# A change to a kernel

A Trainium2 kernel in raw Bass. Each change is traced through the code before it is run; then its result is given, and at the end why.

## The inputs

From the reference program:

~~~python
D_MODEL = 1024
BATCH = 1
SEQ = 512
DEPTH = 2
DEC_BATCH = 8
DEC_SEQ = 8
PAST_LEN = 4096
PAGE_SIZE = 128
EXPAND = 2
D_MIX = EXPAND * D_MODEL
D_SSD = D_MIX // 2
D_RET = D_MIX // 4
D_POOL = D_MIX // 4
SSD_HEAD_DIM = 64
SSD_HEADS = D_SSD // SSD_HEAD_DIM
SSD_GROUPS = 2
SSD_HPG = SSD_HEADS // SSD_GROUPS
SSD_STATE = 128
CONV_WIDTH = 4
CONV_DIM = D_SSD + 2 * SSD_GROUPS * SSD_STATE
SSD_CHUNK = 128
RET_HEADS = 8
RET_HEAD_DIM = D_RET // RET_HEADS
RET_CHUNK = 128
ROPE_BASE = 10000.0
POOL_WINDOWS = (2, 4, 8, 16)
POOL_GROUPS = len(POOL_WINDOWS)
POOL_GROUP_DIM = D_POOL // POOL_GROUPS
POOL_BUF = max(POOL_WINDOWS) - 1
EPS = 1e-6
IN_SIZES = (D_SSD, CONV_DIM, SSD_HEADS, D_RET, D_RET, D_RET, D_RET, D_POOL, D_POOL)
D_IN_PROJ = sum(IN_SIZES)
kernel_name = "hymba_style_ssd_retention_pool_decoder_step"
_drawn_inputs = setup_inputs
def setup_inputs(seed: int = 0) -> dict:
    key = jax.random.key(seed)
    ks = jax.random.split(key, 20)
    f32 = jnp.float32
    nrm = lambda k, s: jax.random.normal(k, s, f32)
    x_prompt = nrm(ks[0], (BATCH, SEQ, D_MODEL))
    x_sample = nrm(ks[1], (DEC_BATCH, DEC_SEQ, D_MODEL))
    state_ssm = 0.1 * nrm(ks[2], (DEPTH, DEC_BATCH, SSD_HEADS, SSD_HEAD_DIM, SSD_STATE))
    state_conv = nrm(ks[3], (DEPTH, DEC_BATCH, CONV_WIDTH - 1, CONV_DIM))
    state_ret = 0.1 * nrm(ks[4], (DEPTH, DEC_BATCH, RET_HEADS, RET_HEAD_DIM, RET_HEAD_DIM))
    state_pool = nrm(ks[5], (DEPTH, DEC_BATCH, POOL_BUF, D_POOL))
    norm_w = 1.0 + 0.02 * nrm(ks[6], (DEPTH, D_MODEL))
    w_in = nrm(ks[7], (DEPTH, D_MODEL, D_IN_PROJ)) * D_MODEL ** -0.5
    conv_w = nrm(ks[8], (DEPTH, CONV_WIDTH, CONV_DIM)) * CONV_WIDTH ** -0.5
    conv_b = 0.02 * nrm(ks[9], (DEPTH, CONV_DIM))
    dt0 = jnp.exp(jax.random.uniform(ks[10], (DEPTH, SSD_HEADS), f32, math.log(1e-3), math.log(1e-1)))
    dt_bias = dt0 + jnp.log(-jnp.expm1(-dt0))
    a_log = jnp.log(jax.random.uniform(ks[11], (DEPTH, SSD_HEADS), f32, 1.0, 16.0))
    d_skip = 1.0 + 0.1 * nrm(ks[12], (DEPTH, SSD_HEADS))
    ssd_norm_w = 1.0 + 0.02 * nrm(ks[13], (DEPTH, D_SSD))
    ret_norm_w = 1.0 + 0.02 * nrm(ks[14], (DEPTH, D_RET))
    pool_w = nrm(ks[15], (DEPTH, POOL_GROUPS, POOL_GROUP_DIM, POOL_GROUP_DIM)) * POOL_GROUP_DIM ** -0.5
    pool_scale = 1.0 + 0.1 * nrm(ks[16], (DEPTH, D_POOL))
    w_out = nrm(ks[17], (DEPTH, D_MIX, D_MODEL)) * D_MIX ** -0.5
    final_norm_w = 1.0 + 0.02 * nrm(ks[18], (D_MODEL,))
    return {"x_prompt": x_prompt, "x_sample": x_sample,
            "state_ssm": state_ssm, "state_conv": state_conv, "state_ret": state_ret, "state_pool": state_pool,
            "norm_w": norm_w, "w_in": w_in, "conv_w": conv_w, "conv_b": conv_b,
            "dt_bias": dt_bias, "a_log": a_log, "d_skip": d_skip,
            "ssd_norm_w": ssd_norm_w, "ret_norm_w": ret_norm_w,
            "pool_w": pool_w, "pool_scale": pool_scale, "w_out": w_out, "final_norm_w": final_norm_w}
def setup_inputs(seed=0):
    import zlib
    import numpy as np
    out = dict(_drawn_inputs(seed))
    spreads = {}
    factors = {'ssd_norm_w': 3.532, 'ret_norm_w': 22.563, 'final_norm_w': 8.461, 'pool_scale': 5.128}
    for name, (base, spread) in spreads.items():
        noise = np.random.default_rng([zlib.crc32(name.encode()), seed]).standard_normal(out[name].shape)
        drawn = base * np.exp(spread * noise) if base else spread * noise
        out[name] = __import__('jax').numpy.asarray(drawn.astype(out[name].dtype))
    for name, factor in factors.items():
        out[name] = (out[name] * factor).astype(out[name].dtype)
    return out
~~~

## The kernel

This version passes the check below. Parts that the changes do not touch are left out, as marked.

~~~python
from contextlib import ExitStack
import numpy as np
import concourse.bass as bass
from concourse import mybir
F32 = mybir.dt.float32
F32R = mybir.dt.float32r
ALU = mybir.AluOpType
ACT = mybir.ActivationFunctionType
P = 128
DEPTH = 2
D_MODEL = 1024
SEQ = 512
NB, NT = 8, 8
SMP = NB * NT
TOK = SEQ + SMP
HALF = TOK // 2
KT = D_MODEL // P
# ... lines 18 to 35 left out
U_POOL = U_CONV + CONV_CHUNKS
U_GRET = U_POOL + 4
U_GPOOL = U_GRET + RP
U_Z = U_GPOOL + 4
U_OUT = U_Z + PAIRS
LAG = 4
# ... lines 42 to 48 stand in the diff
Y_AT = {0: (0, 1, 2), 1: (3, 4, 5), 2: (6, 7)}
RAW = 2
STRIPS = 4
def seq_of(q, i):
    return 4 * (i % 2) + 2 * (i // 2) + q
RET_SEQ_OF = [n // 2 + NB // 2 * (n % 2) for n in range(NB)]
# ... lines 55 to 76 left out
def table_places():
    at, n = {}, 0
    for name, w in (("ident", P), ("blk", P), ("causal", P), ("smask", SMP), ("bmask", 2), ("bpair", NB // 2),
                    ("cos", TOK), ("sin", TOK), ("dmask", RH * CH),
                    ("inner", RP * CH), ("edec", RH), ("sedec", RH),
                    ("cdec", RP), ("scdec", RP), ("cnt", 4 * 16), ("fnw", KT)):
        at[name] = (n, w)
# ... lines 84 to 88 left out
        self.eng, self.chain, self.of, self.n, self.last = eng, chain, of, 0, None
    def go(self, ins, signal=None, n=None, layer=None):
        if signal is None:
            self.n += 1
            signal, n = self.chain, self.n
        else:
            signal, n = self.of(signal, n, layer)
        ins.then_inc(signal, 1)
        self.last = (signal, n)
    def settle(self):
        if self.last is not None:
            self.eng.wait_ge(*self.last)
            self.last = None
# ... lines 102 to 105 left out
def trunk(nc: bass.Bass, a):
    with ExitStack() as ctx:
# ... lines 108 to 119 left out
        def sem(name, per_layer=0):
            s = ctx.enter_context(nc.semaphore(name))
            each[s.num] = per_layer
            return s
        def counted(now):
            def of(signal, n, layer=None):
                return signal, n + each[signal.num] * (now() if layer is None else layer)
            return of
        hin = place("hin", [P, 2, KT, TOK], F32R)
        w_raw = place("w_raw", [P, RAW, KT, P])
# ... lines 130 to 132 left out
        mix = place("mix", [P, 2, 2, 4, TOK], F32R)
# ... lines 134 to 147 left out
        xbc_two = place("xbc", [P, CONV_CHUNKS, TOK + SMP])
        xbc = xbc_two[:, :, 0:TOK]
        qk_at = top[0]
        qk = place("qk", [P, 2 * RP, TOK])
        x = place("x", [P, KT, TOK], at=qk_at)
        vT = place("vT", [P, RP, TOK])
# ... lines 154 to 157 left out
        tmp = place("tmp", [P, 2, TOK])
        two_at = top[0]
        ssq = place("ssq", [P, TOK])
        rstd = place("rstd", [P, TOK])
# ... lines 162 to 170 left out
        stk = place("stacked", [96, TOK])
# ... lines 172 to 183 left out
        cum = stk[0:HEADS, 0:TOK]
        ret_sq = (tmp[:, 0, :], tmp[:, 1, :], xbc[:, 8, :], xbc[:, 9, :])
        rstds = (rstd[:, :], ssq[:, :])
        sq_hi = [place(f"branch_square_high_{g}", [P, TOK], F32R, at=xbc_at + 4 * (TOK + SMP) * (8 + g))[:, :]
                 for g in range(GROUPS)]
        sq_lo = [place(f"branch_square_low_{g}", [P, TOK], F32R, at=(halo_at, cvt_at)[g])[:, :] for g in range(GROUPS)]
        z_gate = [halo[:, 0, 0:TOK], halo[:, 1, 0:TOK], cvt[:, 0, 0:TOK], cvt[:, 1, 0:TOK]]
# ... lines 191 to 198 left out
        kwm = [place("k_to_end_seq_0", [P, RP * P], at=masked)[0:SMP, :],
               place("k_to_end_seq_1", [P, RP * P], at=rw + 4 * 3072)[0:SMP, :],
               stk[0:SMP, 0:RP * P], ssq[0:SMP, 0:RP * P]]
        ones_ = place("ones", [P, P])
        ones = ones_[:, :]
        acc = ctx.enter_context(nc.psum_tensor("acc", [P, 2, 2, 512], F32))
        mb = ctx.enter_context(nc.psum_tensor("misc", [P, 4, 512], F32))
# ... lines 206 to 209 left out
        def acc_of(unit):
            return acc[:, unit % 2, :, 0:HALF]
        def halves(ap):
            return ap.rearrange("p (a n) -> p a n", a=2)
        def cols(t):
            return slice(t * CH, t * CH + (CH if t < TILES - 1 else SMP))
        def rows(t):
            return CH if t < TILES - 1 else SMP
        def cols_twice(t):
            return slice(t * CH, (t + 1) * CH)
        def strip(i):
            return slice(32 * i, 32 * (i + 1))
# ... lines 222 to 229 left out
        s_x = [sem(f"x_loaded_{i}") for i in range(4)]
# ... lines 231 to 233 left out
        w0_in = sem("first_w_part_loaded")
        w0_hi = sem("first_w_part_high")
        w0_lo = sem("first_w_part_split")
        w_hid = sem("w_high", UNITS)
        w_split = sem("w_split", UNITS)
        proj = sem("projected", UNITS)
# ... lines 240 to 246 stand in the diff
        p_lo = sem("raw_h_split", KT)
        h_full = sem("h_scaled", KT)
        h_hi = sem("h_high", KT)
        h_lo = sem("h_split", KT)
        dt_s1 = sem("dt_exp", 1)
# ... lines 252 to 329 left out
        p_half = sem("last_units_projected")
        x_half = sem("last_chunks_updated")
        sq_half = sem("last_chunks_squared")
        add_half = sem("last_squares_added")
        sum_half = sem("last_norm_sum")
        x_weighted = sem("final_weights_in")
# ... lines 336 to 341 stand in the diff
        def raw_h(part, j):
            return mix[:, j // 4, part, j % 4, :]
        block = ctx.enter_context(nc.Block())
        @block.sync
        def _(sp):
            l = 0
            of = counted(lambda: l)
            def load(unit):
                sp.dma_start(w_raw[:, unit % RAW, :, :], a["w"][unit]).then_inc(s_raw[unit % RAW], 16)
            def spread(t):
# ... lines 352 to 354 left out
                if t < TILES - 1:
                    src = a["cum"][0:HEADS * SEQ].rearrange("(t n) -> t n", t=4)[t:t + 1, :]
                    sp.dma_start(decay[:, t % 2, :, :].rearrange("p h n -> p (h n)"),
                                 src.to_broadcast([P, HEADS * CH])).then_inc(done, 16)
                else:
                    src = a["cum"][HEADS * SEQ:].rearrange("(o h n) -> o h n", o=1, h=HEADS)
                    sp.dma_start(decay[:, t % 2, :, 0:SMP], src.to_broadcast([P, HEADS, SMP])).then_inc(done, 16)
# ... lines 362 to 364 left out
            def beside(l, s):
# ... lines 366 to 374 left out
                if s == 8:
# ... lines 376 to 378 left out
                    sp.dma_start(a["cum"][HEADS * SEQ:].rearrange("(h n) -> h n", h=HEADS),
                                 cum[:, SEQ:TOK]).then_inc(cum_out, 16)
                if s == 9:
# ... lines 382 to 384 left out
                    for e in range(2):
                        sp.dma_start(ecs[e * HD:(e + 1) * HD, :, :], by_head[e:e + 1].to_broadcast([HD, PAIRS, SMP]))\
                          .then_inc(ecs_in, 16)
                if s == S_RST - 1:
                    sp.wait_ge(*of(r_s, TILES - 1))
                    for e in range(2):
                        r = slice(e * HD, (e + 1) * HD)
# ... lines 392 to 426 left out
                        for i in range(4):
                            sp.wait_ge(*of(x_out[i], 16, l - 1))
                    for i in range(4):
                        sp.dma_start(x[:, 2 * i:2 * i + 2, :], a["x" if l == 0 else "x_kept"][:, 2 * i:2 * i + 2, :])\
                          .then_inc(x_back[i], 16)
# ... lines 432 to 444 stand in the diff
            for l in range(DEPTH):
                if l:
                    sp.wait_ge(*of(y_lo, KT, l - 1))
                    sp.wait_ge(*of(pool_mm, 4, l - 1))
                sp.dma_start(hvec[:, :], a["hvec"][l]).then_inc(s_par, 16)
# ... lines 450 to 463 left out
                        sp.dma_start(wdt_all[:, :], a["wdt"][l + 1]).then_inc(dt_in, 16)
                    if l + 1 < DEPTH and u in (UNITS - 4, UNITS - 2):
                        keep((u - UNITS + 4) // 2)
                    if l and u in (0, 2):
                        keep(2 + u // 2)
# ... lines 469 to 475 stand in the diff
        def _(pe):
            l = 0
            of = counted(lambda: l)
            def operands(u, k, c):
                if u < EARLY:
# ... lines 481 to 484 left out
            def products(u, half, k):
                unit = whole(l, u)
                out = acc_of(unit)[:, half, :]
                hi, lo = operands(u, k, slice(half * HALF, (half + 1) * HALF))
# ... lines 489 to 492 left out
            def dt_parts(first, end):
                for half in range(2):
                    for k in range(first, end):
                        if half == 0 and l:
                            pe.wait_ge(*of(x_new, OUT_CHUNKS + k + 1, l - 1))
                        elif half == 0 and k % 2 == 0:
                            pe.wait_ge(*of(s_x[k // 2], 16))
                        r = strip(k % 4)
                        mm = pe.matmul(mb[r, half, 0:HALF], wdt[:, k, :], halves(x[:, k, :])[:, half, :],
# ... lines 502 to 504 left out
            def dt_folded():
                pe.wait_ge(*of(dt_part_ok, 1))
                for half in range(2):
                    mm = pe.matmul(mb[0:HEADS, half, 0:HALF], fold, halves(cvt[:, 0, 0:TOK])[:, half, :],
                                   start=True, stop=True)
                mm.then_inc(dt_fold, 1)
            def project_first():
                pe.wait_ge(*of(dt_w_ok, 1))
                dt_parts(0, 2)
                for step in range(KT + LAG):
# ... lines 515 to 519 left out
                    for u, k in ((1, step - LAG), (0, step)):
# ... lines 521 to 526 left out
                        elif k == (0 if u else KT // 2):
# ... lines 528 to 545 left out
            def project(u, between=None, at=KT - 1, then=None, then_at=KT):
                pe.wait_ge(*of(w_split, u + 1))
                o = u - U_OUT
                if u == 1:
                    pe.wait_ge(*of(x_new, 2 * OUT_CHUNKS, l - 1))
                elif o < 2:
                    pe.wait_ge(*of(evac, u - 1))
                else:
                    pe.wait_ge(*of(x_new, o - 1))
                for half in range(2):
                    for k in range(KT):
                        if half == 0 and u == EARLY:
                            pe.wait_ge(*of(h_lo, k + 1))
                        if half == 0 and o == 0:
                            pe.wait_ge(*of(mix_lo, k + 1))
                        if half == 0 and o == OUT_CHUNKS:
                            pe.wait_ge(*of(y_lo, k + 1))
                        mm = products(u, half, k)
                        if half * KT + k == at and between is not None:
                            between()
                        if half * KT + k == then_at and then is not None:
                            then()
# ... lines 568 to 573 stand in the diff
                pe.wait_ge(*of(sqd, KT, at))
                for half in range(2):
                    mm = pe.matmul(mb[:, 2 + half, 0:HALF], ones, halves(last)[:, half, :], start=False, stop=True)
                mm.then_inc(nsum, 1)
            def ssd_turn(t):
                n = rows(t)
# ... lines 580 to 593 left out
            def ssd_y(t):
# ... lines 595 to 605 left out
                for j in range(PAIRS):
# ... lines 607 to 610 left out
                    for e in range(2):
                        h = 2 * j + e
                        r = slice(e * HD, (e + 1) * HD)
# ... lines 614 to 647 left out
            def ret_turn(t):
# ... lines 649 to 656 left out
                for j in range(RP):
                    for e in range(2):
                        r = slice(e * HD, (e + 1) * HD)
# ... lines 660 to 666 left out
            def ret_y(t):
# ... lines 668 to 671 left out
                for j in range(RP):
                    dst = mb[:, 0, j * P:j * P + n]
                    halves_of = [(slice(e * HD, (e + 1) * HD), slice(j * P + e * HD, j * P + (e + 1) * HD))
# ... lines 675 to 683 left out
                if t < TILES - 1:
                    for j in range(RP):
                        for e in range(2):
                            r = slice(e * HD, (e + 1) * HD)
                            c = slice(j * P + e * HD, j * P + (e + 1) * HD)
                            mm = pe.matmul(mb[r, 1, j * HD:(j + 1) * HD], kw[:, c], vtok[:, c], start=True, stop=True)
                    mm.then_inc(r_S, 1)
            def ret_inter(part):
                pe.wait_ge(*of(r0_in, 16))
                for n in range(STRIPS * part, STRIPS * (part + 1)):
                    b = RET_SEQ_OF[n]
                    for j in range(RP):
                        for e in range(2):
                            r = slice(e * HD, (e + 1) * HD)
# ... lines 698 to 702 left out
            def ret_sums(q):
# ... lines 704 to 709 left out
                for j in range(RP):
                    for e in range(2):
                        r = slice(e * HD, (e + 1) * HD)
                        c = slice(j * P + e * HD, j * P + (e + 1) * HD)
# ... lines 714 to 717 left out
            def ret_norm_sum(i):
# ... lines 719 to 723 left out
                for half in range(2):
                    mm = pe.matmul(mb[:, 2 * (i % 2) + half, 0:HALF], blk, halves(ret_sq[i])[:, half, :],
                                   start=True, stop=True)
                mm.then_inc(b_sum, 1)
            def ssd_norm_sum(g):
                pe.wait_ge(*of(b_lo, g + 1))
                pe.wait_ge(*of(b_ln, RP))
                for half in range(2):
                    out = mb[:, 2 * g + half, 0:HALF]
                    pe.matmul(out, ones_r[:, :], halves(sq_hi[g])[:, half, :], start=True, stop=False)
                    mm = pe.matmul(out, ones_r[:, :], halves(sq_lo[g])[:, half, :], start=False, stop=True)
                mm.then_inc(b_sum, 1)
            def pool_mm_(g):
# ... lines 737 to 739 left out
                for half in range(2):
                    mm = pe.matmul(dst[:, half, :], pw[:, g, :], halves(vT[:, g, :])[:, half, :],
                                   start=True, stop=True)
                mm.then_inc(pool_mm, 1)
            def project_last():
# ... lines 745 to 750 left out
                def sum_of(half):
                    out = mb[:, 2 + half, 0:HALF]
                    pe.wait_ge(add_half, half + 1)
                    pe.matmul(out, ones, halves(ssq[:, :])[:, half, :], start=True, stop=False)
                    pe.wait_ge(sq_half, 2 * half + 2)
                    pe.matmul(out, ones, halves(tmp[:, (KT - 1) % 2, :])[:, half, :], start=False,
# ... lines 757 to 768 left out
            for i in range(WARM):
                pe.matmul(mb[:, i % 2, 0:P], ones, ones, start=True, stop=True)
            for l in range(DEPTH):
# ... lines 772 to 775 left out
                for u in range(1, UNITS if l + 1 < DEPTH else UNITS - 2):
                    if U_GPOOL + 2 <= u < U_GPOOL + 6:
                        pe.wait_ge(*of(pool_out, u - U_GPOOL - 1))
                    if u == S_RST:
                        project(u, lambda: ret_inter(0), 2, lambda: ret_inter(1), KT + 1)
                    elif S_RST < u <= S_RST + 2:
                        project(u, lambda: ret_sums(u - S_RST - 1))
                    elif u == S_SST:
# ... lines 784 to 786 left out
                        project(u, beside)
                    elif u == S_SST + 1:
                        project(u, lambda: ssd_inter(1))
                        ssd_inter_turn()
                    elif u == S_SST + 2:
                        project(u, lambda: ssd_sums(0, 0))
                    elif u == S_SST + 3:
                        project(u, lambda: ssd_sums(0, 1), 2)
                        ssd_sums(1, 0)
# ... lines 796 to 802 stand in the diff
                        project(u, lambda: pool_mm_(u - U_GPOOL - 1))
                    elif u > 1 or l:
                        project(u)
                    if u == 2:
                        dt_folded()
                    if U_GPOOL < u < U_GPOOL + 4 and (u - S_SSD) % 2 == 1:
# ... lines 809 to 827 left out
        def _(eng):
# ... lines 829 to 832 left out
            def high(unit):
# ... lines 834 to 836 left out
                go(act(w_hi[:, unit % 2, :, :], w_raw[:, unit % RAW, :, :], ACT.Copy), w_hid, unit + 1, 0)
# ... lines 838 to 846 left out
            def square(j, at):
                go(act(tmp[:, j % 2, :], x[:, j, :], ACT.Square), sqd, j + 1, at)
            def rs(src, n):
                go(act(halves(rstd[:, :]), src, ACT.Ln, scale=1.0 / n, bias=eps[:, 0:1]))
                settle()
                return act(rstd[:, :], rstd[:, :], ACT.Exp, scale=-0.5)
            def norm_rstd(at):
                eng.wait_ge(*of(nsum, 1, at))
                go(rs(mb[:, 2:4, 0:HALF], D_MODEL), n_rstd, 1, at)
            def read_out(u):
                src = acc_of(whole(l, u))
                if u < U_CONV:
# ... lines 859 to 862 left out
                    go(act(halves(qk[:, i, :]), src, ACT.Copy, scale=1.0 if i < RP else HD ** -0.5), evac, u + 1)
                elif u < U_GRET:
# ... lines 865 to 868 left out
                    go(act(hb[:, w:w + HALF], src[:, 0, :], ACT.Copy))
                    go(act(hb[:, w + HALF:w + SEQ], src[:, 1, 0:SEQ - HALF], ACT.Copy))
                    go(act(hb[:, w + SEQ:].rearrange("p (b n) -> p b n", b=NB)[:, :, w:],
                           src[:, 1, SEQ - HALF:].rearrange("p (b n) -> p b n", b=NB), ACT.Copy), evac, u + 1)
                elif u < U_GPOOL:
                    go(act(halves(qk[:, RP + u - U_GRET, :]), src, ACT.Silu), evac, u + 1)
                elif u < U_Z:
# ... lines 876 to 878 left out
                    go(act(halves(tmp[:, i % 2, :]), src, ACT.Silu), evac, u + 1)
                else:
# ... lines 881 to 885 left out
                    go(act(halves(z_gate[i % 4]), src, ACT.Silu), evac, u + 1)
# ... lines 887 to 917 left out
            def two_rstd(i, n):
                for q in range(2):
# ... lines 920 to 922 left out
                    go(act(halves(rstds[q]), mb[:, 2 * q:2 * q + 2, 0:HALF], ACT.Ln, scale=1.0 / n, bias=eps[:, 0:1]),
                       b_ln, i + q + 1)
                settle()
                for q in range(2):
                    go(act(rstds[q], rstds[q], ACT.Exp, scale=-0.5), b_rstd, i + q + 1)
            def ret_slot(t):
                n = rows(t)
                eng.wait_ge(*of(rT, t + 1))
# ... lines 931 to 936 stand in the diff
            for j in range(KT):
# ... lines 938 to 944 stand in the diff
                    high(1)
                if j % 2 == 0:
                    eng.wait_ge(*of(s_x[j // 2], 16))
                raw_high(j, 0)
            for j in range(KT):
                if j >= 2:
                    eng.wait_ge(*of(sq_add, j - 1))
                square(j, 0)
            for l in range(DEPTH):
                for u in range(UNITS if l + 1 < DEPTH else UNITS - 2):
# ... lines 955 to 961 left out
                    if m >= 0:
# ... lines 963 to 967 left out
                        if m >= 2:
                            eng.wait_ge(*of(sq_add, m - 1, l + 1))
# ... lines 970 to 979 left out
                    if u == 0:
                        eng.wait_ge(*of(dt_sum, 1))
                        go(act(halves(cvt[:, 0, 0:TOK]), mb[:, 0:2, 0:HALF], ACT.Copy), dt_part_ok, 1)
# ... lines 983 to 1014 left out
                    if U_CONV < u <= U_POOL:
# ... lines 1016 to 1021 left out
                        go(act(xbc_two[:, k, SEQ:].rearrange("p (a b n) -> p a b n", a=2, b=NB),
                               sampled.unsqueeze(1).to_broadcast([P, 2, NB, NT]), ACT.Silu, bias=cb),
# ... lines 1024 to 1047 left out
                    if S_NORM <= u < S_NORM + GROUPS:
                        g = u - S_NORM
                        for j in range(4 * g, 4 * g + 4):
# ... lines 1051 to 1055 left out
                            go(act(tmp[:, j % 2, :], xbc[:, j, :], ACT.Square), b_sq, RP + j + 1)
# ... lines 1057 to 1063 left out
            def square_half(m, half):
                eng.wait_ge(x_half, 2 * half + m - (KT - 2) + 1)
                go(act(halves(tmp[:, m % 2, :])[:, half, :], halves(x[:, m, :])[:, half, :], ACT.Square),
                   sq_half, 2 * half + m - (KT - 2) + 1)
                settle()
                go(act(halves(x[:, m, :])[:, half, :], halves(x[:, m, :])[:, half, :], ACT.Copy,
                       scale=T("fnw")[:, m:m + 1]), x_weighted, 2 * half + m - (KT - 2) + 1)
            def rstd_of(half):
                r = halves(rstd[:, :])[:, half, :]
                eng.wait_ge(sum_half, half + 1)
                go(act(r, mb[:, 2 + half, 0:HALF], ACT.Ln, scale=1.0 / D_MODEL, bias=eps[:, 0:1]))
                settle()
                go(act(r, r, ACT.Exp, scale=-0.5), rstd_half, half + 1)
            settle()
            eng.wait_ge(*of(sq_add, KT - 2, DEPTH))
# ... lines 1079 to 1085 left out
        def _(eng):
# ... lines 1087 to 1090 left out
            def split(unit):
                eng.wait_ge(*of(w_hid, unit + 1, 0))
                go(V.tensor_tensor(w_lo[:, unit % 2, :, :], w_raw[:, unit % RAW, :, :],
                                   w_hi[:, unit % 2, :, :].bitcast(F32), ALU.subtract), w_split, unit + 1, 0)
            def raw_low(j, at):
                eng.wait_ge(*of(p_hi, j + 1, at))
                go(V.scalar_tensor_tensor(out=raw_h(1, j), in0=x[:, j, :], scalar=v_(V_NW + j),
                                          in1=raw_h(0, j).bitcast(F32), op0=ALU.mult, op1=ALU.subtract), p_lo, j + 1, at)
            def add_square(j, at):
                eng.wait_ge(*of(sqd, j + 1, at))
                settle()
                if j == 0:
                    go(V.tensor_copy(ssq[:, :], tmp[:, j % 2, :]), sq_add, j + 1, at)
                else:
                    go(V.tensor_tensor(ssq[:, :], ssq[:, :], tmp[:, j % 2, :], ALU.add), sq_add, j + 1, at)
            def read_early(u):
                eng.wait_ge(*of(proj, u + 1))
                eng.wait_ge(*of(n_rstd, 1))
                settle()
                src = acc_of(whole(l, u))
                dst = vT[:, u - U_V, :] if u < U_Q else qk[:, u - U_Q, :]
                go(V.tensor_tensor(halves(dst), src, halves(rstd[:, :]), ALU.mult), evac, u + 1)
            def dt_scaled():
# ... lines 1114 to 1116 left out
                go(V.tensor_tensor(halves(dt_raw), mb[0:HEADS, 0:2, 0:HALF], halves(rstd[0:HEADS, :]), ALU.mult),
                   dt_ok, 1)
            def dt_weights(at):
                eng.wait_ge(*of(dt_in, 16, at))
                eng.wait_ge(*of(vec_in, 16, at))
                go(V.tensor_tensor(wdt[:, :, :], wdt[:, :, :], v_(V_NW, KT).unsqueeze(2).to_broadcast([P, KT, DT_W]),
                                   ALU.mult), dt_w_ok, 1, at)
            def scaled(first, end):
                eng.wait_ge(*of(dt_sum, 1))
                for j in range(first, end + 1):
                    if j < end:
                        if l and j % 2 == 0:
                            eng.wait_ge(*of(x_out[j // 2], 16, l - 1))
                        go(V.scalar_tensor_tensor(out=x[:, j, :], in0=x[:, j, :], scalar=v_(V_NW + j),
                                                  in1=rstd[:, :], op0=ALU.mult, op1=ALU.mult), h_full, j + 1)
                    if j > first:
# ... lines 1133 to 1137 left out
            def dt_part(k):
                if k == 0:
                    eng.wait_ge(*of(dt_s1, 1))
                    go(V.tensor_scalar(dt_u, dt_e, 1.0, None, ALU.add), dt_s2, 1)
# ... lines 1142 to 1144 left out
                elif k == 2:
# ... lines 1146 to 1149 left out
                    go(V.scalar_tensor_tensor(out=dt_r, in0=dt_raw, scalar=0.0, in1=dt_r, op0=ALU.max, op1=ALU.add))
                elif k == 3:
                    go(V.tensor_scalar(dt_v, dt_r, na[:, 0:1], -1.0, ALU.mult, ALU.mult))
                    go(V.tensor_copy(stk[32:32 + HEADS, 0:TOK], dt_r))
                    settle()
                    go(V.tensor_tensor_scan(cum, reset, dt_v, 0.0, ALU.mult, ALU.add))
                elif k == 4:
                    for q, (o, n, w) in enumerate(((0, TILES - 1, CH), (SEQ, NB, NT))):
                        cu = cum[:, o:o + n * w].rearrange("p (a b) -> p a b", a=n)
                        lastc = cu[:, :, w - 1:w].to_broadcast([HEADS, n, w])
# ... lines 1160 to 1165 left out
                elif k == 6:
                    eng.wait_ge(*of(wl_ok, 1))
                    go(V.tensor_tensor(stk[64:64 + HEADS, 0:TOK], dt_w, dt_r, ALU.mult))
                    settle()
                    go(V.tensor_copy(gm[0:96, 0, :].rearrange("p (a n) -> p a n", a=2), stk[:, SEQ:].unsqueeze(1).to_broadcast([96, 2, SMP])), stk_ok, 1)
            def conv(i):
# ... lines 1172 to 1179 left out
                go(V.tensor_scalar(o, h[:, 3:3 + CVO], w[3], None, ALU.mult))
                for c in (2, 1, 0):
                    settle()
                    ins = V.scalar_tensor_tensor(out=o, in0=h[:, c:c + CVO], scalar=w[c], in1=o, op0=ALU.mult,
                                                 op1=ALU.add)
# ... lines 1185 to 1188 left out
            def rotate(i):
# ... lines 1190 to 1192 left out
                go(V.stream_shuffle(cvt[:, 0, 0:TOK], q, [(p + 16) % 32 for p in range(32)]))
                settle()
                go(V.tensor_tensor(cvt[:, 1, 0:TOK], cvt[:, 0, 0:TOK], T("sin"), ALU.mult))
                go(V.tensor_tensor(q, q, T("cos"), ALU.mult))
                settle()
                go(V.tensor_tensor(q, q, cvt[:, 1, 0:TOK], ALU.add), rot, i + 1)
# ... lines 1199 to 1216 left out
            def ssd_1(t):
# ... lines 1218 to 1220 left out
                dt_b = tokv[:, t, 32:48].unsqueeze(2).to_broadcast([P, HEADS, HD])
                dw_b = tokv[:, t, 64:80].unsqueeze(2).to_broadcast([P, HEADS, HD])
                settle()
                go(V.tensor_tensor(heads(xdt[:, :]), src, dt_b, ALU.mult))
                go(V.tensor_tensor(heads(xdw[:, :]), src, dw_b, ALU.mult))
                mask = (T("causal") if t < TILES - 1 else T("smask")[0:SMP, :])
                go(V.tensor_tensor(gm[0:n, :, 0:n], mb[0:n, 2, 0:256].rearrange("p (g n) -> p g n", g=2)[:, :, 0:n],
                                   mask.unsqueeze(1).to_broadcast([n, GROUPS, n]), ALU.mult), s_xdt, t + 1)
            def ssd_weights(t):
# ... lines 1230 to 1232 left out
                for g in range(GROUPS):
                    m = decay[0:n, t % 2, 8 * g:8 * g + 8, 0:n]
                    ins = V.tensor_tensor(m, m, gm[0:n, g, 0:n].unsqueeze(1).to_broadcast([n, 8, n]), ALU.mult)
# ... lines 1236 to 1239 left out
            def c_decay(t):
                eng.wait_ge(*of(s_row, t))
                settle()
                for g in range(GROUPS):
                    ins = V.tensor_tensor(cdec_t[:, 8 * g:8 * g + 8, :], cdec_t[:, 8 * g:8 * g + 8, :],
                                          xbc[:, 10 + g, cols(t)].unsqueeze(1).to_broadcast([P, 8, CH]), ALU.mult)
# ... lines 1246 to 1249 left out
            def ssd_2(t):
                n = rows(t)
                if t < TILES - 1:
# ... lines 1253 to 1258 left out
                    else:
                        eng.wait_ge(*of(s_Y, t + 1))
                        settle()
                        go(V.tensor_tensor(heads(hT[:, :]), heads(hT[:, :]),
                                           el[:, :].unsqueeze(2).to_broadcast([P, HEADS, HD]), ALU.mult))
                        settle()
                        go(V.tensor_tensor(hT[:, :], hT[:, :], st, ALU.add), s_h, t + 1)
                    settle()
                eng.wait_ge(*of(s_Y, t + 1))
                for j in range(PAIRS):
# ... lines 1269 to 1273 left out
                    ins = V.scalar_tensor_tensor(out=y, in0=y, scalar=v_(V_DS + j), in1=src, op0=ALU.mult,
                                                 op1=ALU.add)
# ... lines 1276 to 1279 left out
            def ssd_b_seq():
                eng.wait_ge(*of(s_bt, TILES))
                settle()
                for q in range(2):
                    go(V.tensor_scalar(bseq_[:, q, :], btok[:, :, :].rearrange("p g n -> p (g n)"),
                                       T("bmask")[:, q:q + 1], None, ALU.mult), b_seq, q + 1)
            def ssd_decayed(first, end):
                eng.wait_ge(*of(hs_I, first // STRIPS + 1))
                eng.wait_ge(*of(s_row, TILES - 1))
                settle()
                for n in range(first, end):
                    b = SEQ_OF[n]
                    go(V.tensor_tensor(heads(h0[n][:, :]), heads(h0[n][:, :]),
                                       els[:, :, b:b + 1].to_broadcast([P, HEADS, HD]), ALU.mult))
            def ssd_add(q, g):
                eng.wait_ge(*of(hs_S, 2 * q + g + 1))
                settle()
                c = slice(g * 512, (g + 1) * 512)
                for i in range(STRIPS):
                    h = h0[STRIPS * q + i]
                    ins = V.tensor_tensor(h[:, c], h[:, c], mb[:, i, :], ALU.add)
# ... lines 1301 to 1304 left out
            def ssd_sample_y():
# ... lines 1306 to 1308 left out
                for i in range(2):
                    at = slice(i * HD, (i + 1) * HD)
# ... lines 1311 to 1313 left out
                    go(V.tensor_tensor(e_i, e_i, turned, ALU.mult))
                settle()
                go(V.tensor_tensor(xbc[:, 0:8, SEQ:], xbc[:, 0:8, SEQ:], ecs[:, :, :], ALU.add), hs_y, 1)
            def ret_1(t):
# ... lines 1318 to 1325 left out
                go(V.tensor_tensor(pm, mb[0:n, 0:2, :].rearrange("p e (j n) -> p e j n", n=P)[:, :, :, 0:n],
                                   dm[0:n, :, :, 0:n], ALU.mult))
                if t == TILES - 1:
                    settle()
                    go(V.tensor_tensor(pm, pm, T("smask")[0:SMP, :].unsqueeze(1).unsqueeze(1).to_broadcast([n, 2, RP, n]),
                                       ALU.mult))
                go(V.tensor_tensor(heads(kw[0:n, :], RH), heads(mb[0:n, 2, :], RH),
                                   ed.unsqueeze(2).to_broadcast([n, RH, HD]), ALU.mult))
                settle()
                if t < TILES - 1:
                    go(V.tensor_tensor(qd[:, :, :], qk[:, 0:RP, cols(t)], T("inner").rearrange("p (j n) -> p j n", j=RP),
                                       ALU.mult), r_P, t + 1)
                else:
                    for j in range(RP):
                        ins = V.tensor_tensor(qd[:, j, 0:SMP].rearrange("p (b k) -> p b k", b=NB),
                                              qk[:, j, SEQ:].rearrange("p (b k) -> p b k", b=NB),
                                              T("inner")[:, j * CH:j * CH + NT].unsqueeze(1).to_broadcast([P, NB, NT]),
                                              ALU.mult)
# ... lines 1344 to 1347 left out
            def diag(ap, e):
                r = slice(e * HD, (e + 1) * HD)
                return ap[r, :, e * HD:(e + 1) * HD]
            def ret_2(t):
# ... lines 1352 to 1356 left out
                if t < TILES - 1:
# ... lines 1358 to 1363 left out
                    else:
                        for e in range(2):
                            r = slice(e * HD, (e + 1) * HD)
                            go(V.tensor_tensor(diag(rS, e), diag(rS, e),
                                               T("cdec")[r, :].unsqueeze(2).to_broadcast([HD, RP, HD]), ALU.mult))
                        settle()
                        go(V.tensor_tensor(diag(rS, 0), diag(rS, 0), sm[0], ALU.add))
                        go(V.tensor_tensor(diag(rS, 1), diag(rS, 1), sm[1], ALU.add), r_s, t + 1)
            def ret_k_seq():
                settle()
                for m in range(NB // 2):
                    go(V.tensor_scalar(kwm[m], kw[0:SMP, :], T("bpair")[0:SMP, m:m + 1], None, ALU.mult), r_kwm, m + 1)
            def ret_sample_y():
                eng.wait_ge(*of(rs_I, 1))
                settle()
                for e in range(2):
                    r = slice(e * HD, (e + 1) * HD)
                    ins = V.tensor_tensor(qk[r, 0:RP, SEQ:], qk[r, 0:RP, SEQ:],
                                          mb[r, 3 - e, 0:RP * SMP].rearrange("p (j n) -> p j n", j=RP), ALU.add)
# ... lines 1383 to 1386 left out
            def ret_decayed():
                for q in range(2):
                    st = rs0[:, q, :, :, :]
                    go(V.tensor_tensor(st, st, T("scdec").unsqueeze(1).unsqueeze(3).to_broadcast([P, STRIPS, RP, HD]),
                                       ALU.mult))
            def ret_add(q):
# ... lines 1393 to 1395 left out
                go(V.tensor_tensor(st, st, mb[:, :, 0:RP * HD], ALU.add), rs_n, q + 1)
            def pool(i):
# ... lines 1398 to 1401 left out
                while w < WINDOWS[i]:
                    dst = bufs[0]
                    settle()
                    go(V.tensor_tensor(dst[:, 2 * w - 1:PHALO], cur[:, 2 * w - 1:PHALO], cur[:, w - 1:PHALO - w],
                                       ALU.add))
                    cur, w, bufs = dst, 2 * w, bufs[::-1]
                settle()
                go(V.tensor_tensor(cur[:, PB:PB + 16], cur[:, PB:PB + 16], T("cnt")[:, i * 16:(i + 1) * 16], ALU.mult))
                settle()
                raw = halo[:, i % 2, :]
                go(V.scalar_tensor_tensor(out=vT[:, i, 0:SEQ], in0=cur[:, PB:PB + SEQ], scalar=1.0 / WINDOWS[i],
                                          in1=raw[:, PB:PB + SEQ], op0=ALU.mult, op1=ALU.subtract))
# ... lines 1414 to 1416 left out
                go(V.scalar_tensor_tensor(out=vT[:, i, SEQ:].rearrange("p (b k) -> p b k", b=NB), in0=seqs(cur),
                                          scalar=1.0 / WINDOWS[i], in1=seqs(raw), op0=ALU.mult, op1=ALU.subtract),
# ... lines 1419 to 1421 left out
            def pool_gate(i):
                eng.wait_ge(*of(pool_mm, i + 1))
                settle()
                go(V.scalar_tensor_tensor(out=halves(vT[:, i, :]), in0=acc_of(whole(l, U_GPOOL + i)), scalar=v_(V_PS + i),
                                          in1=halves(tmp[:, i % 2, :]), op0=ALU.mult, op1=ALU.mult),
                   pool_out, i + 1)
            def ret_out(i):
# ... lines 1429 to 1431 left out
                go(V.scalar_tensor_tensor(out=q, in0=q, scalar=v_(V_RN + i), in1=rstds[i % 2], op0=ALU.mult,
                                          op1=ALU.mult), b_used, i + 1)
                settle()
                go(V.tensor_tensor(q, q, qk[:, RP + i, :], ALU.mult), ret_full, i + 1)
# ... lines 1436 to 1438 left out
            def z_use(i):
                eng.wait_ge(*of(evac, U_Z + i + 1))
                settle()
                go(V.tensor_tensor(xbc[:, i, :], xbc[:, i, :], z_gate[i % 4], ALU.mult), g_z_used, i + 1)
            go(V.memset(pad[:, :], 0.0))
            go(V.memset(stk[:, :], 0.0))
            go(V.memset(ones, 1.0))
            V.memset(eps[:, :], EPS).then_inc(eps_ok, 1)
            settle()
            dt_weights(0)
            for j in range(KT):
                if j == 1:
# ... lines 1451 to 1457 stand in the diff
                if j == 4:
                    split(1)
                raw_low(j, 0)
            for j in range(KT - 1):
                add_square(j, 0)
            for l in range(DEPTH):
                for u in range(UNITS if l + 1 < DEPTH else UNITS - 2):
# ... lines 1465 to 1472 left out
                    if o >= 0:
                        m = o % OUT_CHUNKS
                        eng.wait_ge(*of(proj, u + 1))
                        if o < OUT_CHUNKS and o % 2 == 0:
                            eng.wait_ge(*of(x_back[o // 2], 16))
                        settle()
                        go(V.tensor_tensor(halves(x[:, m, :]), halves(x[:, m, :]), acc_of(whole(l, u)), ALU.add),
                           x_new, o + 1)
# ... lines 1481 to 1487 stand in the diff
                    if u == UNITS - 4 and l + 1 < DEPTH:
                        dt_weights(l + 1)
                    if u < EARLY:
                        read_early(u)
                        if u < KT // 2:
# ... lines 1493 to 1547 left out
                    if S_NORM <= u < S_NORM + GROUPS:
                        g = u - S_NORM
                        for j in range(4 * g, 4 * g + 4):
                            eng.wait_ge(*of(b_sq, RP + j + 1))
                            settle()
                            if j % 4 == 0:
                                go(V.tensor_copy(z_gate[g], tmp[:, j % 2, :]), b_add, j + 1)
                            else:
                                go(V.tensor_tensor(z_gate[g], z_gate[g], tmp[:, j % 2, :], ALU.add), b_add, j + 1)
                        if g == 0:
                            go(V.tensor_copy(ones_r[:, :], ones))
# ... lines 1559 to 1561 left out
                    for j in Y_AT.get(u - S_NORM - GROUPS - 1, ()):
                        y = xbc[:, j, :]
                        eng.wait_ge(*of(b_rstd, RP + j // 4 + 1))
                        go(V.scalar_tensor_tensor(out=y, in0=y, scalar=v_(V_SN + j), in1=rstds[j // 4],
                                                  op0=ALU.mult, op1=ALU.mult), y_full, j + 1)
# ... lines 1567 to 1570 left out
            def x_of(m, half):
                n = 2 * half + m - (KT - 2) + 1
                xh = halves(x[:, m, :])[:, half, :]
                eng.wait_ge(p_half, n)
                settle()
                go(V.tensor_tensor(xh, xh, acc_of(whole(DEPTH - 1, UNITS - KT + m))[:, half, :], ALU.add), x_half, n)
            def square_of(half):
                s_h = halves(ssq[:, :])[:, half, :]
                eng.wait_ge(sq_half, 2 * half + 1)
                settle()
                go(V.tensor_tensor(s_h, s_h, halves(tmp[:, KT % 2, :])[:, half, :], ALU.add), add_half, half + 1)
            def out_of(first, end, half):
                eng.wait_ge(rstd_half, half + 1)
                eng.wait_ge(x_weighted, 2 * half + 2)
                settle()
                r = halves(rstd[:, :])[:, half, :].unsqueeze(1).to_broadcast([P, 2, HALF])
                for i in range(first, end):
                    two = x[:, 2 * i:2 * i + 2, half * HALF:(half + 1) * HALF]
                    go(V.tensor_tensor(two, two, r, ALU.mult), f_ok, 4 * half + i + 1)
            x_of(KT - 2, 0)
            square_of(0)
            x_of(KT - 1, 0)
            x_of(KT - 2, 1)
            square_of(1)
# ... lines 1595 to 1601 stand in the diff
            l = 0
            lane = Lane(eng, chain_p, counted(lambda: l))
            go, settle, of = lane.go, lane.settle, lane.of
            G = nc.gpsimd
            def fill(i):
                conv_ = i < CONV_CHUNKS
# ... lines 1608 to 1611 left out
                go(G.memset(hb[:, 0:w], 0.0))
                settle()
                go(G.tensor_copy(hb[:, w + SEQ:].rearrange("p (b n) -> p b n", b=NB)[:, :, 0:w], st),
                   halo_in, i + 1)
            def save(i):
# ... lines 1617 to 1623 left out
                go(G.tensor_copy(to[:, 0, :], hb[:, SEQ:w + SEQ]))
                go(G.tensor_copy(to[:, 1:, :], hb[:, w + SEQ:].rearrange("p (b n) -> p b n", b=NB)[:, :, NT:]),
                   halo_saved, i + 1)
                eng.wait_ge(*of(halo_used, i + 1))
            for l in range(DEPTH):
                eng.wait_ge(*of(proj, EARLY))
                go(G.memset(rS[:, :, :], 0.0), r_zero, 1)
# ... lines 1631 to 1640 left out
                go(G.memset(cpad[:, :, :, :], 0.0))
                settle()
                for g in range(GROUPS):
                    for q in range(2):
                        ins = G.tensor_copy(cpad[:, g, q::2, NT * q:NT * (q + 1)],
                                            xbc[:, 10 + g, SEQ:].rearrange("p (b k) -> p b k", b=NB)[:, q::2, :])
                        if g == 0 or q == 0:
                            go(ins)
                        else:
                            settle()
                            go(ins, c_ok, 1)
                eng.dma_start(a["conv_o"][l], cso[:, :, :, :]).then_inc(states_out, 16)
# ... lines 1653 to 1658 stand in the diff
                     for r in range(HD)])
def tables():
    f = np.float32
    t = np.zeros((P, TAB_N), f)
    def put(name, v):
# ... lines 1664 to 1678 left out
    half = HD // 2
# ... lines 1680 to 1699 left out
def resets():
    col = np.arange(TOK)
    start = np.where(col < SEQ, col % CH == 0, (col - SEQ) % NT == 0)
    return np.tile(np.where(start, 0.0, 1.0)[None, :], (HEADS, 1)).astype(np.float32)
_OUTS = {
    "y": (P, KT, TOK), "ssm_p": (DEPTH, P, HEADS * HD), "ssm_s": (DEPTH, NB, P, HEADS * HD),
# ... lines 1706 to 1708 left out
def lay_out(v):
# ... lines 1710 to 1739 left out
    return {
        "x": x.T.reshape(KT, P, TOK).transpose(1, 0, 2), "tab": tab, "reset": resets(), "w": w, "wdt": wdt, "vec": vec,
# ... lines 1742 to 1747 left out
def taken(r):
    y = r["y"].transpose(1, 0, 2).reshape(D_MODEL, TOK).T
# ... lines 1750 to 1763 left out
def program(bacc, arrays):
# ... lines 1765 to 1768 left out
    a["cum"] = nc.dram_tensor("cum_rows", (HEADS * TOK,), F32, kind="Internal").ap()
    a["x_kept"] = nc.dram_tensor("x_kept", (P, KT, TOK), F32, kind="Internal").ap()
# ... lines 1771 to 1779 left out
~~~

## The check

Each version is built for the chip and then run in the instruction-level simulator with its race detector on. The run must end, and the outputs must be finite and agree with the reference within bounds. A version can fail by a data race, a semaphore race, a deadlock, NaN or inf, wrong values, a read of memory that it has not written, or a refusal by the build. The simulator fills memory that was never written with NaN and refuses most reads of bytes that still belong to an earlier tile. The race detector takes semaphore waits and drains, with what follows from them, as order. Queue order serves between TensorE's matmuls and transposes, except in the row-tile case below; on another engine it does not order a compute instruction's write after an earlier compute instruction's read, whatever the distance. It also counts as data races, when nothing orders them, two engines on one PSUM bank and 32-partition quadrant, reads included; two matmuls from different row tiles of one tiling mode into one bank and quadrant; and two Pool instructions in which different Q7 cores both read or both write the same 16 partitions, the cores being counted from each operand's start partition. A wait on an engine's compute instruction covers its earlier compute instructions. Most reads of SBUF or PSUM bytes last written under another tensor's name are refused, padding included.

## Change 1, to the kernel above

~~~diff
--- before.py
+++ after.py
@@ -42,7 +42,7 @@
 EARLY = 5
 DT_AT = 3
 DT_W = 32
-WARM = 16
+WARM = 11
 OUT_CHUNKS = D_MODEL // P
 UNITS = U_OUT + 2 * OUT_CHUNKS
 CONV_ORDER = (8, 9, 10, 11, 0, 1, 2, 3, 4, 5, 6, 7)
@@ -240,7 +240,7 @@
         evac = sem("acc_read", U_OUT)
         x_new = sem("x_updated", 2 * OUT_CHUNKS)
         sqd = sem("squared", KT)
-        sq_add = sem("squares_added", KT - 1)
+        sq_add = sem("squares_added", KT)
         nsum = sem("norm_sum", 1)
         n_rstd = sem("norm_rstd", 1)
         p_hi = sem("raw_h_high", KT)
@@ -336,6 +336,7 @@
         rstd_half = sem("last_norm_rstd")
         f_out = sem("y_stored")
         f_ok = sem("y_ready")
+        f_ok_last = sem("y_last_pair_ready")
         chain_v, chain_a, chain_p = sem("vector_order"), sem("scalar_order"), sem("pool_order")
         def whole(l, u):
             return l * UNITS + u
@@ -432,13 +433,12 @@
             def keep(i):
                 sp.wait_ge(*of(x_new, OUT_CHUNKS + 2 * i + 2, 0))
                 sp.dma_start(a["x_kept"][:, 2 * i:2 * i + 2, :], x[:, 2 * i:2 * i + 2, :]).then_inc(x_out[i], 16)
+            first, rest = slice(0, KT // 2), slice(KT // 2, KT)
             sp.dma_start(vec[:, :], a["vec"][0]).then_inc(vec_in, 16)
+            sp.dma_start(w_raw[:, 0, first, :], a["w"][0][:, first, :]).then_inc(w0_in, 16)
             sp.dma_start(wdt_all[:, :], a["wdt"][0]).then_inc(dt_in, 16)
-            first, rest = slice(0, KT // 2), slice(KT // 2, KT)
-            for i in range(4):
+            for i in range(1, 4):
                 sp.dma_start(x[:, 2 * i:2 * i + 2, :], a["x"][:, 2 * i:2 * i + 2, :]).then_inc(s_x[i], 16)
-                if i == 0:
-                    sp.dma_start(w_raw[:, 0, first, :], a["w"][0][:, first, :]).then_inc(w0_in, 16)
                 if i == 1:
                     sp.dma_start(w_raw[:, 0, rest, :], a["w"][0][:, rest, :]).then_inc(s_raw[0], 16)
                     load(1)
@@ -469,7 +469,10 @@
             for half in range(2):
                 c = slice(half * HALF, (half + 1) * HALF)
                 for i in range(4):
-                    sp.wait_ge(f_ok, 4 * half + i + 1)
+                    if half == 1 and i == 3:
+                        sp.wait_ge(f_ok_last, 1)
+                    else:
+                        sp.wait_ge(f_ok, 4 * half + i + 1)
                     sp.dma_start(a["y"][:, 2 * i:2 * i + 2, c], x[:, 2 * i:2 * i + 2, c]).then_inc(f_out, 16)
             sp.wait_ge(f_out, 16 * 8)
         @block.tensor
@@ -568,6 +571,13 @@
                 mm.then_inc(proj, 1)
             def norm_sum(at):
                 last = tmp[:, (KT - 1) % 2, :]
+                if at:
+                    pe.wait_ge(*of(sq_add, KT, at))
+                    for half in range(2):
+                        mm = pe.matmul(mb[:, 2 + half, 0:HALF], ones, halves(ssq[:, :])[:, half, :],
+                                       start=True, stop=True)
+                    mm.then_inc(nsum, 1)
+                    return
                 pe.wait_ge(*of(sq_add, KT - 1, at))
                 for half in range(2):
                     pe.matmul(mb[:, 2 + half, 0:HALF], ones, halves(ssq[:, :])[:, half, :], start=True, stop=False)
@@ -796,7 +806,7 @@
                     elif u == S_SST + 4:
                         project(u, lambda: ssd_sums(1, 1), KT)
                     elif u == S_NORM + 3:
-                        project(u, lambda: (ssd_norm_sum(0), ssd_norm_sum(1)), 2)
+                        project(u, lambda: (ssd_norm_sum(0), ssd_norm_sum(1)), 4)
                     elif u == S_RN + 2:
                         project(u, lambda: (ret_norm_sum(2), ret_norm_sum(3)), KT + KT // 2)
                     elif U_GPOOL < u < U_GPOOL + 4 and (u - S_SSD) % 2 == 0:
@@ -931,6 +941,7 @@
                 if t > 0:
                     eng.wait_ge(*of(r_S, t))
                 go(act(vtok[0:n, :], mb[0:n, 3, :], ACT.Copy), r_v, t + 1)
+            eng.dma_start(x[:, 0:2, :], a["x"][:, 0:2, :]).then_inc(s_x[0], 16)
             eng.preload_act_table_set("natural_log_exp_and_others")
             eng.wait_ge(*of(eps_ok, 1))
             eng.wait_ge(*of(vec_in, 16))
@@ -938,7 +949,7 @@
                 if j == 1:
                     eng.wait_ge(w0_in, 16)
                     go(act(w_hi[:, 0, 0:KT // 2, :], w_raw[:, 0, 0:KT // 2, :], ACT.Copy), w0_hi, 1)
-                if j == 2:
+                if j == 4:
                     eng.wait_ge(*of(s_raw[0], 16))
                     go(act(w_hi[:, 0, KT // 2:KT, :], w_raw[:, 0, KT // 2:KT, :], ACT.Copy), w_hid, 1, 0)
                 if j == 4:
@@ -1451,7 +1462,7 @@
                     eng.wait_ge(w0_hi, 1)
                     go(V.tensor_tensor(w_lo[:, 0, 0:KT // 2, :], w_raw[:, 0, 0:KT // 2, :],
                                        w_hi[:, 0, 0:KT // 2, :].bitcast(F32), ALU.subtract), w0_lo, 1)
-                if j == 2:
+                if j == 4:
                     eng.wait_ge(*of(w_hid, 1, 0))
                     go(V.tensor_tensor(w_lo[:, 0, KT // 2:KT, :], w_raw[:, 0, KT // 2:KT, :],
                                        w_hi[:, 0, KT // 2:KT, :].bitcast(F32), ALU.subtract), w_split, 1, 0)
@@ -1481,7 +1492,7 @@
                         if o >= OUT_CHUNKS:
                             if l + 1 < DEPTH:
                                 raw_low(m, l + 1)
-                            if m < KT - 1:
+                            if m < KT - 1 or l + 1 < DEPTH:
                                 add_square(m, l + 1)
                             if not ahead and whole(l, u) + 2 < DEPTH * UNITS:
                                 split(whole(l, u) + 2)
@@ -1595,7 +1606,7 @@
             out_of(0, 2, 0)
             x_of(KT - 1, 1)
             out_of(2, 4, 0)
-            out_of(0, 4, 1)
+            out_of(0, 3, 1)
             lane.close()
         @block.gpsimd
         def _(eng):
@@ -1653,6 +1664,12 @@
                 eng.dma_start(a["pool_o"][l], pso[:, :, :, :]).then_inc(states_out, 16)
                 eng.wait_ge(*of(states_out, 32))
                 eng.wait_ge(*of(halo_used, 16))
+            two = x[:, KT - 2:KT, HALF:TOK]
+            r = halves(rstd[:, :])[:, 1, :].unsqueeze(1).to_broadcast([P, 2, HALF])
+            eng.wait_ge(x_weighted, 4)
+            eng.wait_ge(rstd_half, 2)
+            settle()
+            go(G.tensor_tensor(two, two, r, ALU.mult), f_ok_last, 1)
             lane.close()
 def rot_order():
     return np.array([16 * (r // 32) + r % 32 if r % 32 < 16 else 32 + 16 * (r // 32) + r % 32 - 16
~~~

### Trace

1. Hunks in order.
- `WARM` goes from 16 to 11: warm-up matmuls into `mb`.
- `sq_add` changes its per-layer count from `KT - 1` = 7 to `KT` = 8.
- A new semaphore `f_ok_last` is added.
- Sync start: the first half of `w_raw` unit 0 moves ahead of `wdt_all`, and x pair 0 leaves this queue.
- Sync end: the store of half 1, pair 3 waits on `f_ok_last`.
- `norm_sum(at)` for nonzero `at` waits `of(sq_add, KT, at)` and multiplies `ssq` only, into `mb` banks 2 and 3.
- The `ssd_norm_sum` pair moves from position 2 to position 4 of its projection.
- ScalarE issues the x pair 0 DMA, and the second half of `w_hi` moves from j = 2 to j = 4.
- VectorE's second half of `w_lo` moves from j = 2 to j = 4.
- `add_square(7, l + 1)` now also runs when `l + 1 < DEPTH`.
- VectorE's `out_of(0, 4, 1)` becomes `out_of(0, 3, 1)`, and Pool multiplies the last pair.

2. `WARM`. The loop `for i in range(WARM)` writes `mb[:, i % 2, 0:P]` with `start=True, stop=True`, and nothing counts these matmuls. Eleven still cover banks 0 and 1, and later TensorE writes there follow on the same queue. This closes.

3. Start-up loads. Does any reader lose its wait? `s_x[0]` is still raised by 16, now from the ScalarE DMA, and `raw_high(0, 0)` follows `eng.wait_ge(*of(s_x[j // 2], 16))`. The DMA carries its own completion semaphore, so the change of queue does not matter. `w0_in` has one DMA and one wait of 16. At start-up `dt_in` is still raised once. This closes.

4. The move from j = 2 to j = 4. On ScalarE, at j = 4, the `w_hid` increment for unit 0 comes before `high(1)`, so the semaphore takes 1 and then 2. VectorE at j = 4 waits `w_hid` 1, writes the second half of `w_lo`, raises `w_split` to 1, and then runs `split(1)`. Could there be a cycle? ScalarE in this prologue waits on `w0_in`, `s_raw[0]` and `s_x`, which are DMAs, plus whatever `high(1)` waits on. VectorE's `raw_low(0..3)` needs only `p_hi` 1 to 4, which ScalarE gives before j = 4. No cycle shows in the printed lines.

5. The `sq_add` count. `counted` gives `signal, n + each[signal.num] * layer`, so with `each` = 8 the targets are n, n + 8 and n + 16 for `at` = 0, 1 and 2. The actual increments must match these, because `ins.then_inc(signal, 1)` adds one each time whatever `n` says.

Round `at` = 0: `for j in range(KT - 1): add_square(j, 0)` gives j = 0..6, hence 7 increments. The hunk does not change this loop. `norm_sum(0)` keeps `pe.wait_ge(*of(sq_add, KT - 1, at))`, which is 7, and folds square 7 in with a matmul. The value is 7 at the end.

Round `at` = 1, l = 0: `if m < KT - 1 or l + 1 < DEPTH` is true for m = 0..7, giving 8 increments. The value goes 8, 9, ..., 15.

Round `at` = 2, l = 1: the loop ends at `UNITS - 2`, so m = 0..5 and there are 6 increments. The value ends at 21.

6. Could an eighth increment of round 0 sit in an omitted line? The old constants settle it: with 7 per layer, 7 + 7 + 6 = 20 equals the final wait `of(sq_add, KT - 2, DEPTH)` = 6 + 14 = 20. The old program was exact with seven increments in round 0, and no hunk adds one there. So the new count is short by one from round 1 on.

7. The waits of round 1 against those values. ScalarE, for m >= 2, has `eng.wait_ge(*of(sq_add, m - 1, l + 1))`: m = 2 asks for 9, which `add_square(1, 1)` supplies after square 1. At m = 7 the wait asks for 14, supplied by `add_square(6, 1)`. Each is one add stricter than needed but can be met.

VectorE's own `settle` may meet it earlier. `add_square(0, 1)` raises the semaphore to 8 but `lane.last` records (`sq_add`, 9). If the next `go` on that lane is not `split`, the next `settle()` waits for 9 on the engine that must supply it, and VectorE stops. The `split` behind `add_square` runs only under `not ahead`, and the definition of `ahead` is left out, so the exact first stop is not settled by this path.

8. `norm_sum(1)` does not depend on that. It waits `of(sq_add, KT, 1)` = 8 + 8 = 16. The value after all of round 1 is 15. The sixteenth increment is `add_square(0, 2)`, made when l = 1 reaches the output chunks, after `proj` of units that TensorE issues in layer 1. That layer's normalised work needs this sum: `read_early` waits `of(n_rstd, 1)`, and `norm_rstd` waits `of(nsum, 1, at)`, which the blocked matmul raises. The call site of `norm_sum` is left out, but a TensorE stream waiting there cannot issue the later projections that supply the increment. Even if the call were placed later, `read_early` could not free `acc` until `nsum` rises. The wait closes a cycle.

9. The last printed wait confirms the shortage independently: `eng.wait_ge(*of(sq_add, KT - 2, DEPTH))` asks for 6 + 16 = 22, and the total ever made is 7 + 8 + 6 = 21. ScalarE would stop there for good even if round 1 were passed.

10. The new `norm_sum` data. `ssq` would hold squares 0 to 7 in round 1 and the two matmuls use `start=True, stop=True`, so the sum itself is the same as before. Only the target number is wrong.

11. The `ssd_norm_sum` move from position 2 to 4. It stays inside the first half of unit `S_NORM + 3`, still on TensorE with its `b_lo` and `b_ln` waits. The later position does not remove a wait. No fault is seen.

12. Pool's final multiply. Operands are `x` (plain F32) and `rstd` in SBUF, legal for GpSimd. `x_weighted` 4 is n = 2 + 1 + 1 for m = 7, half 1, the last of four, and ScalarE raises it; `rstd_half` 2 is the Exp of half 1. VectorE's `out_of(0, 3, 1)` touches chunks 0 to 5 only, so no bytes overlap, and both engines merely read `rstd`. Sync waits `f_ok` up to 4 + 2 + 1 = 7 and then `f_ok_last` 1, matching 4 + 3 VectorE increments and one Pool increment. This part closes.

13. Weighing: the new stores, the moved loads and the Pool multiply hold up. The per-layer constant 8 does not agree with seven increments in round 0. The shortage is fixed by counts and so occurs on every schedule; no printed new access gives an earlier race. The forecast is a hang at the layer 0 to layer 1 boundary, in a VectorE `settle` or at TensorE's wait for 16.

Verdict before the run: it deadlocks (chance of passing: 3 in 100).

### Result

The version deadlocked.

~~~text
DeadlockException: Deadlock detected!
simulate(): machine quiescent with 44 timeline(s) still parked — deadlock:
  core 0 I-10442: parked on SemWait { wait: SyncWait { sync_type: semaphore, id: 119, ant_name: Some("w_high"), wait_mode: sem_ge_imm, wait_value: Some(63), wait_reg: None }, receive_overhead_ns: 7 }
  core 0 I-11576: parked on SemWait { wait: SyncWait { sync_type: semaphore, id: 121, ant_name: Some("projected"), wait_mode: sem_ge_imm, wait_value: Some(65), wait_reg: None }, receive_overhead_ns: 35 }
  core 0 I-331: parked on SemWait { wait: SyncWait { sync_type: semaphore, id: 120, ant_name: Some("w_split"), wait_mode: sem_ge_imm, wait_value: Some(63), wait_reg: None }, receive_overhead_ns: 0 }
  core 0 I-4325: parked on SemWait { wait: SyncWait { sync_type: semaphore, id: 125, ant_name: Some("squares_added"), wait_mode: sem_ge_imm, wait_value: Some(16), wait_reg: None }, receive_overhead_ns: 29 }
[cut]
~~~

## Trying a fix

Step 8 found it: "squares_added" is parked on 16, `of(sq_add, KT, 1)`, while rounds 0 and 1 supply 15; "projected" 65 and "w_high" 63 follow likely. Round 0 must make an eighth increment. Folding square 7 there too also mends step 9's 22.

~~~diff
--- before.py
+++ after.py
@@ -571,18 +571,8 @@
                 mm.then_inc(proj, 1)
             def norm_sum(at):
-                last = tmp[:, (KT - 1) % 2, :]
-                if at:
-                    pe.wait_ge(*of(sq_add, KT, at))
-                    for half in range(2):
-                        mm = pe.matmul(mb[:, 2 + half, 0:HALF], ones, halves(ssq[:, :])[:, half, :],
-                                       start=True, stop=True)
-                    mm.then_inc(nsum, 1)
-                    return
-                pe.wait_ge(*of(sq_add, KT - 1, at))
+                pe.wait_ge(*of(sq_add, KT, at))
                 for half in range(2):
-                    pe.matmul(mb[:, 2 + half, 0:HALF], ones, halves(ssq[:, :])[:, half, :], start=True, stop=False)
-                pe.wait_ge(*of(sqd, KT, at))
-                for half in range(2):
-                    mm = pe.matmul(mb[:, 2 + half, 0:HALF], ones, halves(last)[:, half, :], start=False, stop=True)
+                    mm = pe.matmul(mb[:, 2 + half, 0:HALF], ones, halves(ssq[:, :])[:, half, :],
+                                   start=True, stop=True)
                 mm.then_inc(nsum, 1)
             def ssd_turn(t):
@@ -1470,5 +1460,5 @@
                     split(1)
                 raw_low(j, 0)
-            for j in range(KT - 1):
+            for j in range(KT):
                 add_square(j, 0)
             for l in range(DEPTH):
~~~

Increments become 8, 8 and 6, so the waits for 16 and 22 are met. In round 0 TensorE waits for 8, after VectorE has read square 7 and finished `ssq`; `nsum` then still guards reuse of `tmp` and `ssq`. ScalarE's squares need only earlier adds, so no cycle is added. The remaining risk is a left-out line or a second fault in the moved loads or the Pool multiply. Chance of passing: 88 in 100.

The patched version passed the check.

The run confirms the count: rounds 0 and 1 now supply 16, and the final wait for 22 is met. The patched version was not run on a chip. The patch cures the fault but gives up round 0's fold of square 7 by matmul, so the `ssq` matmuls of round 0 now wait for square 7 and its add. "Round 0 must make an eighth increment" holds only with the constant 8; 7, with a separate semaphore for the eighth add, would also serve.

## Why change 1 failed

The deciding rule, from the code of `counted`, is that for the targets to be exact a per-layer offset must equal the increments made in every earlier round. Before the change the constant was `KT - 1`, and rounds 0 and 1 each made 7 increments, so every target matched. A chip would hang too: the Trainium skill's page on debugging hangs lists unsatisfiable semaphore waits as a usual cause.

The trace in hindsight. The forecast was right. Steps 5, 6 and 8 decided it, and they hold. Step 4's list of ScalarE's waits leaves out `eps_ok`, which VectorE raises before its loop, `vec_in`, a DMA, and `sq_add` in the loop of squares behind the moved code; none of them makes a cycle.

Step 7 rested on the left-out definition of `ahead`. Its alternative stop, a VectorE `settle` at 9, is not in the printed part of the message, and the wait for "w_high" at 63, the one that `split(62)` makes, suggests that VectorE had passed it. Step 8 left open where `norm_sum` is called; the parked wait for 16 fits its having been reached.

Step 9's shortage was never reached by the failing run. Step 10's "the same as before" holds up to rounding: square 7 is now added to `ssq` on VectorE instead of being summed by its own matmul.

To carry over. When a change adds an increment to a semaphore whose waits are offset by a fixed count per layer, recount every round, prologue and shortened last layer included, against that constant; for the targets to be exact, every round before the last must make exactly that many. Otherwise the extra increment can have its own semaphore.
